# A change to a kernel

A Trainium2 kernel in Tile. Each change is traced through the code before it is run; then its result is given, and at the end why.

## The inputs

From the reference program:

~~~python
D_MODEL = 1024
BATCH = 1
SEQ = 1024
DEPTH = 2
GRID_W = 64
CTX_LEN = 256
N_EVEN = (DEPTH + 1) // 2
N_ODD = DEPTH // 2
N_MOD = 6
EPS = 1e-6
ROPE_THETA = 10000.0
BLOCK = 128
NEG_INF = -1e30
CONV_A_DIM = D_MODEL // 2
CONV_A_WIDTH = 31
WIN_HEADS = 8
WIN_KV_HEADS = 2
WIN_HEAD_DIM = 64
WINDOW = 128
LRU_DIM = D_MODEL // 2
LRU_BLOCKS = 8
LRU_BLOCK_DIM = LRU_DIM // LRU_BLOCKS
LRU_CONV_WIDTH = 4
LRU_C = 8.0
MLA_HEADS = 8
MLA_Q_RANK = 384
MLA_KV_RANK = 256
MLA_NOPE = 64
MLA_ROPE = 32
MLA_V = 64
FFN_DIM = 2816
FFN_CONV_WIDTH = 3
AB_IN = 2 * CONV_A_DIM + (WIN_HEADS + 2 * WIN_KV_HEADS) * WIN_HEAD_DIM
AB_OUT = CONV_A_DIM + WIN_HEADS * WIN_HEAD_DIM
CD_IN = 2 * LRU_DIM + MLA_Q_RANK + MLA_KV_RANK + MLA_ROPE
CD_OUT = LRU_DIM + MLA_HEADS * MLA_V
kernel_name = "hybrid_prefix_dit_block"
~~~

The reference program's inputs, by name, type and shape:

~~~text
x: float32 [1, 1024, 1024]
c: float32 [1, 1024]
ctx: float32 [1, 256, 1024]
c_ctx: float32 [1024]
w_mod: float32 [2, 1024, 6144]
b_mod: float32 [2, 6144]
norm_g: float32 [2, 4, 1024]
ffn_w_up: float32 [2, 1024, 5632]
ffn_conv_w: float32 [2, 3, 2816]
ffn_conv_b: float32 [2, 2816]
ffn_w_down: float32 [2, 2816, 1024]
ab_w_in: float32 [1, 1024, 1792]
a_conv_w: float32 [1, 31, 512]
a_conv_b: float32 [1, 512]
a_ln_g: float32 [1, 512]
a_ln_b: float32 [1, 512]
b_sink: float32 [1, 8]
ab_w_out: float32 [1, 1024, 1024]
cd_w_in: float32 [1, 1024, 1696]
lru_conv_w: float32 [1, 2, 4, 512]
lru_conv_b: float32 [1, 2, 512]
lru_gate_w: float32 [1, 2, 2, 8, 64, 64]
lru_gate_b: float32 [1, 2, 2, 512]
lru_lambda: float32 [1, 2, 512]
mla_q_norm: float32 [1, 384]
mla_w_uq: float32 [1, 384, 768]
mla_kv_norm: float32 [1, 256]
mla_w_ukv: float32 [1, 256, 1024]
cd_w_out: float32 [1, 1024, 1024]
~~~

## The kernel

This version passes the check below. Parts that the changes do not touch are left out, as marked.

~~~python
from collections import deque
from contextlib import ExitStack, contextmanager
import numpy as np
import concourse.bass as bass
import concourse.tile as tile
from concourse import mybir
from concourse._compat import with_exitstack
from concourse.masks import make_identity
F32 = mybir.dt.float32
F32R = mybir.dt.float32r
AF = mybir.ActivationFunctionType
ALU = mybir.AluOpType
AX = mybir.AxisListType
PSUM = bass.MemoryType.PSUM
DRAM = bass.MemoryType.DRAM
D = 1024
SEQ = 1024
CTX = 256
FF = 2816
NF = FF // 128
EPS = 1e-6
TOK = (512, 512, 256)
OFF = (0, 512, 1024)
GRP = 3
W3 = 1
YV = 2.5
YC = 30.0
YP2 = 18.0
LAGC = 2
GRPS = 3, 3, 3, 3, 3, 3, 1, 3
SQB = 3
P0W = "V"
YR = 6.0
YP = 18.0
YL = 1.5, 1.0, 1.5
YM = 3.0
YM0 = 4.0
YF = 6.0
O0 = "G"
MS = ((0, 5), (1, 1), (1, 0), (1, 2), (1, 4), (1, 3), (1, 5)), ()
PTAPS = 8
WS = {"p0": P0W, "o0": O0, "f0": "GV", "c0": "GV", "p1": "GV", "m1": "G", "o1": "V", "f1": "G"}
PB0 = 4
LAG0 = 3
PT0 = 5
E0 = "VSV"
PROJ0 = "g0 g1 q0 g2 q1 g3 k q23".split()
CY = 7.0
VS = (2, 2, 2, 2, 3, 3, 3, 3, 1, 1)
# ... lines 50 to 55 stand in the diff
YU = 14.0
PACE = 2.3
N0 = "SG"
QE0 = "VGG"
LY = (2.0, 1.0, 1.0, 2.0, 1.0, 1.0)
GY = 30.0, 4.0
DH = "s"
DL = "s"
QE00 = "GVV"
KE = "VV"
LY0 = 10.0
PROJ1 = "cxkgr"
ORD0 = "BABABABABB"
PO1 = (), ("n+++++nn",)
PO0 = (), (), ()
PU0 = (), (), ()
LNT = "GVV"
LNS = (), ("n+++++++", "V"), ("n+++++++", "V")
TQ = ()
GL = ()
XTS = 1
YRL = 3.0
Y0L = 1.0
TE = "VGVGVGVV"
TC = 4
YB = {2: 0, 5: 1.5}
YBL = 1.0
YBP = {2: 0, 5: 2.0}
YXO = 2.0
TH = 1
OR0 = ()
GO0 = 0, 1, 2
YPO = 0, 1
U2 = 0, 1
PU1 = (), ("n+++++nn",)
@with_exitstack
def tile_backbone(ctx: ExitStack, tc: tile.TileContext, a: dict, out: bass.AP):
    nc = tc.nc
    V, S, G, T = nc.vector, nc.scalar, nc.gpsimd, nc.tensor
    DQ = {"s": nc.sync, "a": nc.scalar, "g": nc.gpsimd}
    cst = ctx.enter_context(tc.tile_pool(name="cst", bufs=1))
    pgp = ctx.enter_context(tc.tile_pool(name="pgp", bufs=24))
    wrp = ctx.enter_context(tc.tile_pool(name="wrp", bufs=2))
    wgp = ctx.enter_context(tc.tile_pool(name="wgp", bufs=2))
    wmp = [None]
    tp = ctx.enter_context(tc.tile_pool(name="tp", bufs=2))
# ... lines 102 to 110 left out
    def nm(s):
        uid[0] += 1
        return f"{s}{uid[0]}"
    psum_pools(mm=4)
# ... lines 115 to 126 left out
    ph = [None]
# ... lines 128 to 144 left out
    def spawn(gen, key="norm"):
        flows.setdefault(key, deque()).append([gen, 0.0])
# ... lines 147 to 162 left out
    def interleave(x, y, order):
        for o in order:
            next(x if o == "A" else y, None)
        for z in (x, y):
            for _ in z:
                pass
    def bank():
        return psum["mm"].tile([128, 512], F32, tag="mm", name=nm("mm"))
# ... lines 171 to 174 left out
    def ptmp(shape, dt, s, bufs):
        return ph[0].tile(shape, dt, tag=s, name=nm(s), bufs=bufs)
# ... lines 177 to 183 left out
    def gcopy(dst, src):
        G.tensor_scalar(dst, src, 1.0, 1.0, ALU.mult, ALU.mult)
    def norm1(e, dst, src, sc):
        if e == "S":
            S.mul(dst, src, sc)
        else:
            (G if e == "G" else V).tensor_scalar(dst, src, sc, 1.0, ALU.mult, ALU.mult)
    def f32(ap):
        return ap.bitcast(F32)
# ... lines 193 to 220 left out
    at = {}
# ... lines 222 to 226 left out
    def params(r, st):
        n = 0
        for key, ap in rows[r]:
            nc.scalar.dma_start(st[n:n + ap.shape[0]], ap)
            n += ap.shape[0]
        yield 6.0
        ps = bank()
        T.transpose(ps[:, 0:n], st[0:n], ident[0:n, 0:n])
# ... lines 235 to 242 left out
    def load_w(src, nk, m=128):
        raw = rawp[0].tile([128, 8, 128], F32, tag="wr", name=nm("wr"), **({} if rawp[0] is wrp else {"bufs": 3}))
        nc.sync.dma_start(raw[:, 0:nk, 0:m], src)
        return raw
    def split_w(raw, nk=8, m=128, pages=False, pool=None, **kw):
        hi, lo = (page([128, 8, 128], F32R, x) if pages else (pool or wgp).tile([128, 8, 128], F32R, tag=x, name=nm(x), **kw) for x in ("wh", "wl"))
        S.copy(hi[:, 0:nk, 0:m], raw[:, 0:nk, 0:m])
        e = WS[ws[0]]
        wn[0] += 1
        (G if e[wn[0] % len(e)] == "G" else V).tensor_sub(lo[:, 0:nk, 0:m], raw[:, 0:nk, 0:m], f32(hi[:, 0:nk, 0:m]))
        return hi, lo
    third = [0, 0]
    def wcol(w, c0, m=128, pool=None, **kw):
        third[1] += 1
        if third[0] and third[1] % 3 == 0:
            pool, kw = ph[0], {"bufs": third[0]}
        nk = w.shape[0] // 128
        return split_w(load_w(w[:, c0:c0 + m].rearrange("(k p) m -> p k m", p=128), nk, m), nk, m, pool=pool, **kw)
    def gemm(ps, w, xh, xl, order=None):
        n = len(xh)
        order = order or range(n)
        for i, k in enumerate(order):
            wh, wl = w[0][:, k], w[1][:, k]
            T.matmul(ps, wh, xh[k], start=i == 0, stop=False)
            T.matmul(ps, wh, xl[k], start=False, stop=False)
            T.matmul(ps, wl, xh[k], start=False, stop=i == n - 1)
        pump(n * max(256, ps.shape[1]) / 800.0)
    def split(src, hi, lo):
        r = S.copy(hi, src)
        V.tensor_sub(lo, src, f32(hi))
        return r
    sc = cst.tile([128, 8, 32], F32, name="sc")
    G.memset(sc, 0.0)
# ... lines 276 to 279 left out
    def mods(l, idx, pre=None, pool=None):
        w = 512 if pre else (256 if pool else 128)
        def load(n, q):
            raw = (pool or wmp[0]).tile([128, 4, w], F32, tag="wm", name=nm("wm"), bufs=2)
            c0 = idx * D + n * w
            nc.sync.dma_start(raw, a["w_mod"][l, q * 512:q * 512 + 512, c0:c0 + w].rearrange("(k p) m -> p k m", p=128))
            return raw
        def fin(ps, n):
            t = tmp(w)
            (S.copy if pool else V.tensor_copy)(t, ps)
            yield YF
            pr = bank()
# ... lines 292 to 295 left out
        if pre:
            pss = [bank(), bank()]
# ... lines 298 to 307 left out
        for n in range(nn):
            ps = bank()[:, 0:w]
# ... lines 310 to 316 left out
    def mods_v(l, idx):
        nv, w = (1 if l and idx > 1 else 2), 256
        raws = deque()
        def load(i):
            raw = wmp[0].tile([128, w], F32, tag="wm", name=nm("wm"), bufs=2)
            n, k = divmod(i, 8)
            nc.sync.dma_start(raw, a["w_mod"][l, k * 128:k * 128 + 128, idx * D + n * w:idx * D + n * w + w])
            raws.append(raw)
        load(0)
        for i in range(32):
# ... lines 327 to 329 left out
            raw, (n, k) = raws.popleft(), divmod(i, 8)
            if k == 0:
                acc = wmp[0].tile([128, nv, w], F32, tag="wa", name=nm("wa"), bufs=1)
            for v in range(nv):
                if k == 0:
                    V.tensor_scalar(acc[:, v], raw, sc[:, k, v:v + 1], None, ALU.mult)
                else:
                    V.scalar_tensor_tensor(acc[:, v], raw, sc[:, k, v:v + 1], acc[:, v], ALU.mult, ALU.add)
# ... lines 338 to 340 left out
            pr = bank()
# ... lines 342 to 353 left out
    def mod_pages(l, idx):
        res = []
        for k in range(8):
            res.append(page([128, 1024], F32, "wm"))
# ... lines 358 to 363 left out
    def rstd_y(acc, n, d):
        nt = n // 128
        pc = bank()
        for t in range(nt):
            for i, s in enumerate(acc):
                T.matmul(pc[:, t:t + 1], s[:, t * 128:t * 128 + 128], ones[:, 0:1], start=i == 0, stop=i == len(acc) - 1)
        st = tp.tile([128, 3, 4], F32, tag="rst", name=nm("rst"), bufs=3)
        v, y, q = (st[:, j, 0:nt] for j in range(3))
        V.tensor_scalar(v, pc[:, 0:nt], 1.0 / d, EPS, ALU.mult, ALU.add)
        V.tensor_scalar(y.bitcast(I32), v.bitcast(I32), -0.5, 1597463007.0, ALU.mult, ALU.add)
        for _ in range(3):
# ... lines 375 to 384 left out
    def rstd_b(dg, n):
        pb = bank()[:, 0:n]
        T.matmul(pb, ones, dg.rearrange("p t m -> p (t m)"), start=True, stop=True)
        return pb
    class Sq:
        def __init__(self, n, plan="n+++++++", eng="G"):
            self.n, self.acc, self.plan, self.eng, self.i = n, [], plan, V if eng == "V" else G, 0
        def add(self, src):
# ... lines 393 to 396 left out
            if new:
                self.acc.append(t)
            else:
                self.eng.tensor_add(self.acc[-1], t, self.acc[-1])
    def rstd(sq, d, res, yr=YR):
        dg = rstd_a(sq.acc, sq.n, d)
        yield yr
        res.append(rstd_b(dg, sq.n))
    def prenorm(l, g, xs, si, gi, hs, sq=None, dg=None, yb=0):
# ... lines 406 to 416 left out
        h = acts(g, 8, F32R, "hh"), acts(g, 8, F32R, "hl")
        for i in range(8):
# ... lines 419 to 424 left out
            else:
                S.activation(t, t, AF.Identity, bias=sh)
                S.copy(h[0][i], t)
                G.tensor_sub(h[1][i], t, f32(h[0][i]))
# ... lines 429 to 431 left out
    def postnorm(l, g, ys, sq, gi, xs, nx=None, yb=0):
# ... lines 433 to 435 left out
        for i in range(8):
            t = tmp(n)
            V.scalar_tensor_tensor(t, ys[i], mcol(l, gi, i, g), r[0], ALU.mult, ALU.mult)
            (G if yb and i in GL else V).tensor_add(xs[i], xs[i], t)
# ... lines 440 to 444 left out
    def update(l, g, ys, sq, gi, after=None, store=True, nxt=None, hs=None, plan=()):
# ... lines 446 to 462 left out
    def x_store(g, xs, after=None):
# ... lines 464 to 467 left out
    def x_new(g):
        w = 2 if g < 2 else 4
        xpages[g] = [page([128, w, TOK[g]], F32, "x") for _ in range(8 // w)]
        return [xpages[g][i // w][:, i % w] for i in range(8)]
    def x_load(g, after=None):
# ... lines 473 to 477 left out
    def x_raw(g):
# ... lines 479 to 481 left out
        for t in range(TOK[g] // 128):
            r = page([128, D], F32, "xr")
            nc.sync.dma_start(r, src[t0 + t * 128:t0 + t * 128 + 128])
            raws.append(r)
        return raws
    def x_in(g, raws):
        xs, sq = x_new(g), Sq(TOK[g])
        for i in range(8):
            ps = bank()
            for t, r in enumerate(raws):
                T.transpose(ps[:, t * 128:t * 128 + 128], r[:, i * 128:i * 128 + 128], ident)
            (S.copy if i % 2 else V.tensor_copy)(xs[i], ps[:, 0:TOK[g]])
# ... lines 494 to 502 left out
    def outproj(w, cat, g, make, plan=lambda g: (), order=None):
        n = TOK[g]
        ys, sq = make(g), Sq(n, *plan(g))
        for o in range(8):
            wt = wcol(w, o * 128)
            ps = bank()[:, 0:n]
            gemm(ps, wt, *cat[g], order)
            last = S.copy(ys[o], ps)
# ... lines 511 to 514 left out
    CW, UW = SEQ + 15 + CTX, SEQ + 15 + CTX + 30
    COFF = (0, 512, SEQ + 15)
    def mixer0(hs, nxt, xs0):
        w = a["ab_w_in"][0]
        pc = ph[0]
        rcos, rsin = pc.tile([128, 1024], F32, name="rcos", bufs=1), pc.tile([128, 1024], F32, name="rsin", bufs=1)
        protr = pc.tile([128, 3, 128], F32R, name="protr", bufs=1)
        with tc.tile_pool(name="m0a", bufs=1) as pa:
            prep = proj0(hs, w, pa, rcos, rsin, protr, xs0)
        psum_side("big", 2)
        cat = Lazy()
        with tc.tile_pool(name="m0b", bufs=1) as pb:
            attn0(pb, *prep, cat)
        ws[0] = "o0"
        with tc.tile_pool(name="m0o", bufs=8 * len(YPO)) as po:
            for i, g in enumerate(GO0):
                if i < 2:
                    spawn(cat.load(GO0[i + 1]), "cat")
                ys, sq, last = outproj(a["ab_w_out"][0], cat, g, (lambda g: [po.tile([128, 512], F32, tag="y", name=nm("y")) for _ in range(8)]) if g in YPO else (lambda g: acts(g, 8, F32, "y")), lambda g: PO0[g], range(7, -1, -1) if g in OR0 else None)
                drain("cat")
# ... lines 535 to 539 left out
    def proj0(hs, w, pa, rcos, rsin, protr, xs0):
        def conv(i, U):
# ... lines 542 to 544 left out
            S.activation(A, U[:, 15:15 + CW], AF.Identity, scale=wc(15), bias=cols("acb", i))
# ... lines 546 to 548 left out
            for c in range(nch):
                for k in pt[c::nch]:
                    P = pa.tile([128, CW], F32, tag="cp", name=nm("cp"), bufs=2)
                    G.tensor_scalar(P, U[:, k:k + CW], wc(k), 1.0, ALU.mult, ALU.mult)
                    if B is not None:
                        G.tensor_add(P, P, B)
                    B = P
# ... lines 556 to 562 left out
        st = pa.tile([128, CW], F32, tag="cp", name=nm("par"), bufs=2)
        for r in range(1, 5):
            spawn(params(r, st[:, r * 128 - 128:r * 128]), "par")
# ... lines 566 to 570 left out
        def glu(i):
            U = pa.tile([128, UW], F32, tag="u", name=nm("u"), bufs=2)
            for o in (0, SEQ + 15, UW - 15):
                G.memset(U[:, o:o + 15], 0.0)
            wt = wcol(w, 512 + i * 128)
            for g in range(3):
                ps = bank()[:, 0:TOK[g]]
# ... lines 578 to 582 left out
            for g in range(3):
                ps = bank()[:, 0:TOK[g]]
# ... lines 585 to 591 left out
        def kvproj():
# ... lines 593 to 595 left out
            wk, wv = wcol(w, 1536), wcol(w, 1664)
            for g in range(3):
                n = TOK[g]
                ps = bank()[:, 0:n]
                gemm(ps, wk, *hs[g])
                if g < 2:
                    kh, kl = tmp(dt=F32R), tmp(dt=F32R)
                    split(ps, kh, kl)
                else:
                    V.tensor_copy(KFC[:, 0], ps)
                p2 = bank()[:, 0:n]
                gemm(p2, wv, *hs[g])
                S.copy(VF[:, OFF[g]:OFF[g] + n] if g < 2 else KFC[:, 1], p2)
                if g < 2:
                    pp = bank()
# ... lines 611 to 616 left out
        def kstack(kv):
            for src, (h0, l0) in ((KF, KH[kv]), (KFC[:, 0], (KH[2][:, kv, 0], KH[2][:, kv, 1]))):
                p0 = 64 * kv
                src = src[p0:p0 + 64]
                for q0 in (p0, 64 - p0):
                    S.copy(h0[q0:q0 + 64], src)
                for q0 in (0, 64):
                    (V if KE[kv] == "V" else G).tensor_sub(l0[q0:q0 + 64], src, f32(h0[p0:p0 + 64]))
        def vstack(VP, VC):
            for g in range(3):
                nt = TOK[g] // 128
                vs = VF[:, OFF[g]:OFF[g] + 512] if g < 2 else KFC[:, 1]
                pt = bank()
                for t in range(nt):
                    T.transpose(pt[:, t * 128:t * 128 + 128], vs[:, t * 128:t * 128 + 128], ident)
                S.copy(VC if g == 2 else VP[:, g * 512:g * 512 + 512], pt[:, 0:TOK[g]])
        def qstack(i, res):
            QX = [V if e == "V" else G for e in (QE0 if i else QE00)]
            RAW = [(page([128, 1024], F32R, "sraw"), ptmp([128, 256], F32R, "srawc", 4)) for _ in range(2)]
            ROT = [page([128, 1024], F32R, "srot") for _ in range(2)]
            res[i] = RAW, ROT
            for g in range(3):
# ... lines 639 to 642 left out
                for j in range(2):
                    p0 = 64 * j
                    S.copy(dst[j][p0:p0 + 64], src[p0:p0 + 64])
                    QX[0].tensor_sub(dst[j][64 - p0:128 - p0], src[p0:p0 + 64], f32(dst[j][p0:p0 + 64]))
                yield 4.0
                if g < 2:
                    pp = bank()
# ... lines 650 to 656 left out
                    for j in range(2):
                        p0 = 64 * j
                        r = ROT[j][:, OFF[g]:OFF[g] + n]
                        S.copy(r[p0:p0 + 64], m1[p0:p0 + 64])
# ... lines 661 to 663 left out
        def stacks():
            KH.extend([page([128, 1024], F32R, "k") for _ in range(2)] for _ in range(2))
            KH.append(page([128, 2, 2, 256], F32R, "kc"))
            spawn(qstack(0, qs), "q")
            kstack(0)
        def qproj(*ii):
            wts = [wcol(w, 1024 + i * 128) for i in ii]
            for g in range(3):
                for i, wt in zip(ii, wts):
                    ps = bank()[:, 0:TOK[g]]
# ... lines 674 to 679 left out
        for k, step in enumerate(PROJ0):
            if 1 <= k <= 3:
                spawn(mods(0, 1 + k, None, pa), "bg")
            if step[0] == "g":
                glu(int(step[1]))
            elif step[0] == "q":
                qproj(*(int(q) for q in step[1:]))
# ... lines 687 to 692 left out
    def attn0(pc, KH, KC, vstack, kstack, qstack, qs, cat):
        msk = pc.tile([128, 1152], F32, name="msk")
        nc.scalar.dma_start(msk, a["win_mask"])
        sink = pc.tile([128, 8], F32, name="sink")
        nc.scalar.dma_start(sink, a["b_sink"].to_broadcast([128, 8]))
        nsink = pc.tile([128, 8], F32, name="nsink")
        V.tensor_scalar_mul(nsink, sink, -1.0)
        cath, catl = [[], [], []], [[], [], []]
        def load(g):
# ... lines 702 to 707 left out
            e = V if LNT[g] == "V" else G
# ... lines 709 to 712 left out
            pm = bank()[:, 0:n]
# ... lines 714 to 723 left out
            for i in range(4):
                S.activation(cs[i], cs[i], AF.Silu, scale=cols("alg", i), bias=cols("alb", i))
# ... lines 726 to 728 left out
            for i in range(4):
# ... lines 730 to 732 left out
                S.copy(h4[i], cs[i])
                G.tensor_sub(l4[i], cs[i], f32(h4[i]))
            cat[g] = h4 + cath[g], l4 + catl[g]
        cat.load = load
        def scores(i, b, RAW, ROT, res):
            kv = i // 2
            pair = pc.tile([128, 1282], F32, tag="p", name=nm("p"), bufs=PB0).rearrange("p (j n) -> p j n", j=2)
            mx = pc.tile([128, 2], F32, tag="mx", name=nm("mx"), bufs=4)
            nmx = pc.tile([128, 2], F32, tag="nmx", name=nm("nmx"), bufs=4)
            den = pc.tile([128, 2], F32, tag="den", name=nm("den"), bufs=4)
            ss = []
            for j in range(2):
# ... lines 745 to 759 left out
                if j == 0:
                    gcopy(pair[:, :, n], sink[:, 2 * i:2 * i + 2])
                    res += [[pair[:, j] for j in range(2)], kt]
                V.tensor_tensor_reduce(out=pair[:, j, 0:n], in0=s[:, 512 - nw:768], in1=mk, op0=ALU.add, op1=ALU.max, scale=1.0, scalar=-3.0e38, accum_out=mx[:, j:j + 1])
# ... lines 764 to 766 left out
            for j in range(2):
                S.activation(pair[:, j, 0:n + 1], pair[:, j, 0:n + 1], AF.Exp, bias=nmx[:, j:j + 1], accum_out=den[:, j:j + 1])
                yield
            V.reciprocal(den, den)
            for j in range(2):
                norm1(N0[j], pair[:, j, 0:n], pair[:, j, 0:n], den[:, j:j + 1])
        pos = {}
        def pv(i, b, ps, kt, ofs, g):
            v0 = 64 * (i // 2)
            if ofs == 0:
                pos[i, g] = bank()
            po = pos[i, g]
            prev = None
            def mms():
                ks, pts = prev
                for k, t in enumerate(ks):
                    src, o = (VP, t * 128 + v0) if t < 8 else (VC, t * 128 - 1024 + v0)
                    for j in range(2):
                        T.matmul(po[64 * j:64 * j + 64, ofs:ofs + 128], src[:, o:o + 64], pts[:, k * 256 + j * 128:k * 256 + j * 128 + 128], start=t == kt[0], stop=t == 9)
            for o in range(0, len(kt), 2):
                ks = kt[o:o + 2]
                pt = bank()
# ... lines 789 to 791 left out
                pts = pc.tile([128, 512], F32, tag="pt", name=nm("pt"), bufs=PT0)
                n = 256 * len(ks)
                {"S": S.copy, "V": V.tensor_copy, "G": gcopy}[E0[o // 2]](pts[:, 0:n], pt[:, 0:n])
# ... lines 795 to 800 left out
            if ofs + 128 == TOK[g]:
                split(po[:, 0:TOK[g]], cath[g][i], catl[g][i])
        VC = pc.tile([128, 256], F32, name="vc")
        VP = page([128, 1024], F32, "vp")
        vstack(VP, VC)
        pend = deque(iter(()) for _ in range(LAG0))
        for i in range(4):
# ... lines 808 to 814 left out
            for b in range(10):
# ... lines 816 to 820 left out
                if b == 1 and i == 3:
                    spawn(load(0), "cat")
                res = []
                interleave(scores(i, b, RAW, ROT, res), pend.popleft(), ORD0)
                pend.append(pv(i, b, res[0], res[1], (b % 4) * 128, g))
                pump(4.0)
            drain("q")
        for p in pend:
            for _ in p:
                pass
        drain("cat")
# ... lines 832 to 838 left out
    def rot_w(dst, src):
        d = dst.rearrange("p k (a b c) -> p k a b c", a=2, b=2)
        s = src.rearrange("p k (a b c) -> p k a b c", a=2, b=2)
        for k in range(dst.shape[1]):
            G.tensor_scalar(d[:, k, :, 0], s[:, k, :, 1], -1.0, 1.0, ALU.mult, ALU.mult)
            gcopy(d[:, k, :, 1], s[:, k, :, 0])
    def lru_setup(pc):
        GW = [page([128, 8, 128], F32, "gw") for _ in range(2)]
        for d in range(2):
            G.memset(GW[d], 0.0)
# ... lines 849 to 852 left out
        e, z, z2, p = (pc.tile([128, 8], F32, name=nm("sp"), tag=f"sp{q}", bufs=1) for q in range(4))
        S.activation(e, lam, AF.Abs)
        S.activation(e, e, AF.Exp, scale=-1.0)
# ... lines 856 to 866 left out
        sp = pc.tile([128, 2, 8], F32, name="sp8", bufs=1)
        V.tensor_scalar(sp[:, 0], p, 8.0, None, ALU.mult)
        V.tensor_scalar(sp[:, 1], p, -8.0, None, ALU.mult)
        tiny = pc.tile([128, 1], F32, name="tiny", bufs=1)
        V.memset(tiny, 1e-34)
        return GW, sp, tiny
    def lru(todo, x5, GW, sp, tiny, done):
# ... lines 874 to 876 left out
        def taps(i):
            XB = x5("xb", 1)
            for o in (0, 1027, 1286):
                G.memset(XB[:, o:o + 3], 0.0)
# ... lines 881 to 884 left out
            for d in range(2):
                x = x5("xc", 4)[:, 0:XW]
                XC.append(x)
# ... lines 888 to 896 left out
        for i in range(4):
# ... lines 898 to 902 left out
            R, I, TT = ([x5(n, 2)[:, 0:XW] for _ in range(2)] for n in ("r", "i", "tt"))
            for d in range(2):
# ... lines 905 to 907 left out
                for q, dst in ((0, R[d]), (1, I[d])):
                    for g in range(3):
                        ps = bank()[:, 0:TOK[g]]
                        T.matmul(ps, GW[d][:, q * 4 + i], seg(x, g), start=True, stop=True)
                        last = S.activation(seg(dst, g), ps, AF.Sigmoid, bias=cols("lgb", (d * 2 + q) * 4 + i))
                    yield LY[1]
                G.tensor_mul(I[d], I[d], x)
            for d in range(2):
                c0 = d * 4 + i
                last = gate(S.activation(TT[d], R[d], AF.Tanh, scale=sp[:, 0, c0:c0 + 1]), last)
            if i + 1 in todo:
                XN = yield from taps(i + 1)
            yield LY[2]
            for d in range(2):
                c0 = d * 4 + i
                gate(S.activation(R[d], R[d], AF.Exp, scale=sp[:, 1, c0:c0 + 1]), last)
            A2 = XC
            for d in range(2):
                last = S.activation(A2[d], R[d], AF.Square)
                V.scalar_tensor_tensor(TT[d], A2[d], 1.0, TT[d], ALU.add, ALU.mult)
            yield LY[3]
            for d in range(2):
                gate(S.activation(TT[d], TT[d], AF.Sqrt, bias=tiny), last)
            yield LY[4]
            for d in range(2):
                V.tensor_mul(TT[d], TT[d], I[d])
                st = (lambda t, p, q: t[:, p:q][:, ::-1]) if d else (lambda t, p, q: t[:, p:q])
                V.tensor_tensor_scan(st(A2[d], 1027, XW), st(R[d], 1027, XW), st(TT[d], 1027, XW), 0.0, ALU.mult, ALU.add)
                init = A2[d][:, 1027:1028] if d else A2[d][:, XW - 1:XW]
                V.tensor_tensor_scan(st(A2[d], 0, 1024), st(R[d], 0, 1024), st(TT[d], 0, 1024), init, ALU.mult, ALU.add)
                yield LY[5]
            G.tensor_add(A2[0][:, 0:1024], A2[0][:, 0:1024], A2[1][:, 0:1024])
            DQ[DH].dma_start(hsd[:, i], A2[0][:, 0:1024])
            done(i, "h")
    def mixer1(hs, nxt):
        pc = ph[0]
        w = a["cd_w_in"][0]
        tab = pc.tile([128, 1024], F32, name="tab", bufs=1)
        nc.scalar.dma_start(tab[64:96], a["rope2_s"][64:96])
        nc.scalar.dma_start(tab[96:128], a["rope2_c"][96:128])
        KR = pc.tile([128, 1280], F32, name="kr", bufs=1)
        G.memset(KR[64:128], 0.0)
        G.memset(KR[96:97, 0:SEQ], -1.0)
        wv = []
        psum_side("ca", 1)
# ... lines 953 to 959 stand in the diff
                if g < 1:
                    spawn(cat.load(1), "cat")
                ys, sq, last = outproj(a["cd_w_out"][0], cat, g, lambda g: acts(g, 8, F32, "y") if g else [po.tile([128, 512], F32, tag="y", name=nm("y")) for _ in range(8)], lambda g: PO1[g])
                drain("cat")
                spawn(update(1, g, ys, sq, 2, last, True, (1, 3, 4), nxt, PU1[g]))
            pumping[0] = True
            while (1, 0) not in posted:
                advance(flows["norm"])
            pumping[0] = False
    def proj1(hs, w, pa, tab, KR, wv):
        def x5(s, n):
            return pa.tile([128, 1289], F32, tag=s, name=nm(s), bufs=n)
        def normed(nt, gs, c0, dst, key, d):
            drain("nrm")
            sq = [Sq(TOK[g]) for g in gs]
            for i in range(nt):
                wt = wcol(w, c0 + i * 128)
                for g in gs:
                    n = TOK[g]
                    ps = bank()[:, 0:n]
                    gemm(ps, wt, *hs[g])
                    t = tmp(n)
                    V.tensor_copy(t, ps)
                    nc.sync.dma_start(dst[:, i, OFF[g]:OFF[g] + n], t)
                    sq[g].add(t)
            def fin():
                yield KY[0]
                for g in gs:
                    n = TOK[g]
                    r = []
                    yield from rstd(sq[g], d, r)
                    for i in range(nt):
                        t = tmp(n)
                        nc.sync.dma_start(t, dst[:, i, OFF[g]:OFF[g] + n])
                        V.scalar_tensor_tensor(t, t, cols(key, i), r[0], ALU.mult, ALU.mult)
                        nc.sync.dma_start(dst[:, i, OFF[g]:OFF[g] + n], t)
                    yield KY[1]
            spawn(fin(), "nrm")
        def gated(i, key):
            ready.setdefault(i, set()).add(key)
            if len(ready[i]) < 2:
# ... lines 1001 to 1015 left out
        def p_xb():
            for gs in ((0, 1), (2,)):
                for i in range(4):
                    wt = wcol(w, i * 128)
                    for g in gs:
                        n = TOK[g]
                        ps = bank()[:, 0:n]
# ... lines 1023 to 1027 left out
                        todo.add(i)
        def p_cq():
            normed(3, (0, 1), 1024, cqd, "qn", 384)
        def p_kv():
            normed(2, (0, 1, 2), 1408, kvd, "kvn", 256)
        def p_kr():
            wkr = load_w(w[:, 1664:1696].rearrange("(k p) m -> p k m", p=128), 8, 32)
            stg = wrp.tile([128, 8, 128], F32, tag="wr", name=nm("stg"))
            G.memset(stg[:, :, 0:64], 0.0)
            gcopy(stg[:, :, 96:128], wkr[:, :, 0:32])
            rot_w(stg[:, :, 64:96], wkr[:, :, 0:32])
            wt = split_w(stg)
            for g in range(3):
                n = TOK[g]
                ps = bank()[:, 0:n]
                gemm(ps, wt, *hs[g])
                sl = slice(OFF[g], OFF[g] + n)
                if g < 2:
                    t = tmp(n)
                    t2 = tmp(n)
                    V.tensor_mul(t[64:96], ps[64:96], tab[64:96, sl])
                    V.tensor_mul(t2[64:96], ps[96:128], tab[96:128, sl])
                    V.tensor_add(KR[64:96, sl], t[64:96], t2[64:96])
                else:
                    V.tensor_copy(KR[96:128, sl], ps[96:128])
        def p_gt():
            for i in range(4):
                if i == VW:
                    raw = wrp.tile([128, 8, 128], F32, tag="wr", name=nm("wr"))
                    src = a["mla_w_ukv"][0].rearrange("(k p) (h t m) -> t p k h m", p=128, t=2, m=64)
                    for k in range(2):
                        nc.sync.dma_start(raw[:, 4 * k:4 * k + 4].rearrange("p a (h m) -> p (a h) m", m=64), src[1, :, k])
                    wv.extend(split_w(raw, pages=True))
                wt = wcol(w, 512 + i * 128)
                for g in range(2):
                    ps = bank()
                    gemm(ps, wt, *hs[g])
                    t = tmp()
                    S.activation(t, ps, AF.Gelu_apprx_tanh)
                    DQ[DL].dma_start(cld[:, i, OFF[g]:OFF[g] + 512], t)
                gated(i, "g")
        for p in PROJ1:
# ... lines 1070 to 1076 stand in the diff
            n = TOK[g]
            h, l = acts(g, 2, F32R, "kvh"), acts(g, 2, F32R, "kvl")
            for i in range(2):
                t = tmp(n)
                nc.sync.dma_start(t, kvd[:, i, OFF[g]:OFF[g] + n])
                last = split(t, h[i], l[i])
                if g == GK:
                    after = last
            ckv.append((h, l))
        NK = 3
        K = []
        for _ in range(NK):
            kh, kl, kc = page([128, 1024], F32R, "kh"), page([128, 1024], F32R, "kl"), pc.tile([128, 2, 256], F32R, tag="kc", name=nm("kc"), bufs=NK)
            if not K:
                split(KR[64:128, 0:SEQ], kh[64:128], kl[64:128])
                split(KR[64:128, SEQ:], kc[64:128, 0], kc[64:128, 1])
            else:
                for dst, src in zip((kh, kl, kc), K[0]):
                    gcopy(dst[64:128], f32(src[64:128]))
            K.append((kh, kl, kc))
        cq, cqp = [], [[page([128, 1024], F32R, nm_) for nm_ in ("cqh", "cql")] for _ in range(3)]
        for g in range(2):
            sl = slice(OFF[g], OFF[g] + 512)
            for i in range(3):
                t = tmp()
                nc.sync.dma_start(t, cqd[:, i, sl])
                split(t, cqp[i][0][:, sl], cqp[i][1][:, sl])
            cq.append(([c[0][:, sl] for c in cqp], [c[1][:, sl] for c in cqp]))
        def kseg(h, g):
            kh, kl, kc = K[h % NK]
            return (kh[:, OFF[g]:OFF[g] + 512], kl[:, OFF[g]:OFF[g] + 512]) if g < 2 else (kc[:, 0], kc[:, 1])
        wuq = a["mla_w_uq"][0].rearrange("(k p) (h m) -> h p k m", p=128, m=96)
# ... lines 1109 to 1134 stand in the diff
            G.tensor_sub(lo, raw, f32(hi))
            return hi, lo
        def w_load(h):
            rk = None
            if h % 2 == 0:
                rk = wrp.tile([128, 8, 128], F32, tag="wr", name=nm("wr"))
                for k in range(2):
                    nc.sync.dma_start(rk[:, k].rearrange("p (h m) -> p h m", h=2), wukv[0, :, k, h:h + 2])
            raw = load_w(wuq[h], 3, 96)
            yield
            wk = split_s(rk[:, 0:2], "wk", None if h else after) if rk is not None else None
            stg = wrp.tile([128, 8, 128], F32, tag="wr", name=nm("stg"))[:, 0:3]
            gcopy(stg[:, :, 0:64], raw[:, 0:3, 0:64])
            gcopy(stg[:, :, 96:128], raw[:, 0:3, 64:96])
            rot_w(stg[:, :, 64:96], raw[:, 0:3, 64:96])
            W[h] = wk, split_s(stg, "wq", None if h else after)
            yield
        def k_piece(h, g):
            ps = bank()[:, 0:TOK[g]]
            gemm(ps, W[h][0], *ckv[g])
            for j in range(2):
                kh, kl = kseg(h + j, g)
                S.copy(kh[0:64], ps[64 * j:64 * j + 64])
                V.tensor_sub(kl[0:64], ps[64 * j:64 * j + 64], f32(kh[0:64]))
        def q_piece(h, g):
            if g == 0:
                Q[h] = [page([128, 1024], F32R, "q") for _ in range(3)]
            sl = slice(OFF[g], OFF[g] + 512)
            ps = bank()
            gemm(ps, W[h][1], *cq[g])
            q, t, t2 = tmp(), tmp(), tmp()
            S.copy(q, ps)
            V.tensor_mul(t[64:96], q[64:96], tab[64:96, sl])
            V.tensor_mul(t2[64:96], q[96:128], tab[96:128, sl])
            V.tensor_add(q[64:96], t[64:96], t2[64:96])
            yield
            qh, ql, qc = (x[:, sl] for x in Q[h])
            S.copy(qh, q)
            V.tensor_sub(qc, q, f32(qh))
            G.tensor_sub(ql, q, f32(qh))
            yield
        def guard(h, g):
            qh, ql, _ = Q[h]
            kh, _, kc = K[h % NK]
            mt = pc.tile([128, 4, 3], F32, tag="mt", name=nm("mt"), bufs=2)
# ... lines 1180 to 1182 left out
                    ps = psum["sx"].tile([128, 512], F32, tag="sx", name=nm("sx"))
                    T.matmul(ps, qh[0:96, q0:q0 + 128], kh[0:96, 512 * s:512 * s + 512], start=True, stop=True)
                    V.tensor_reduce(out=mt[:, b, s:s + 1], in_=ps, op=ALU.max, axis=AX.X)
                    yield
                if b % 2 == 0:
                    pc_ = psum["sx"].tile([128, 512], F32, tag="sx", name=nm("sx"))
                T.matmul(pc_[:, 256 * (b % 2):256 * (b % 2) + 256], qh[:, q0:q0 + 128], kc[:, 0], start=True, stop=True)
                if b % 2:
                    V.tensor_reduce(out=mt[:, b - 1:b + 1, 2], in_=pc_.rearrange("p (b n) -> p b n", b=2), op=ALU.max, axis=AX.X)
                    yield
            mm_ = pc.tile([128, 4], F32, tag="mm4", name=nm("mm4"), bufs=2)
            V.tensor_reduce(out=mm_, in_=mt, op=ALU.max, axis=AX.X)
            yield
            ps = bank()
            T.transpose(ps[0:4, 0:128], mm_, ident)
            m4 = pc.tile([4, 128], F32R, tag="m4", name=nm("m4"), bufs=2)
            V.tensor_copy(m4, ps[0:4, 0:128])
            for b in range(4):
                q0 = OFF[g] + b * 128
                nc.sync.dma_start(f32(ql[96:97, q0:q0 + 128]), f32(m4[b:b + 1]))
            guarded.add((h, g))
        def lead(h):
            while now[0] < h - 1:
                yield
            if h % 2 == 0:
                for g in range(3):
                    k_piece(h, g)
                    yield
            yield from q_piece(h, 0)
            yield from guard(h, 0)
            yield from q_piece(h, 1)
            if h < 7:
                yield from w_load(h + 1)
            yield from guard(h, 1)
        def leads():
            yield from w_load(0)
            for h in range(8):
                yield from lead(h)
        def head(h, g):
            qh, ql, qc = (x[:, OFF[g]:OFF[g] + 512] for x in Q[h])
            kh, kl, kc = K[h % NK]
# ... lines 1224 to 1231 stand in the diff
                    a_, b_ = kh[:, t * 128:t * 128 + 128], kl[:, t * 128:t * 128 + 128]
                    T.matmul(st, b_[0:96], qh[0:96], start=True, stop=False)
                    T.matmul(st, a_[0:96], qh[0:96], start=False, stop=False)
                    T.matmul(st, a_[0:97], ql[0:97], start=False, stop=True)
                else:
                    a_, b_ = kc[:, 0, (t - 8) * 128:(t - 7) * 128], kc[:, 1, (t - 8) * 128:(t - 7) * 128]
                    T.matmul(st, b_, qh, start=True, stop=False)
# ... lines 1239 to 1247 stand in the diff
                yield
            for t in range(10 - PVD, 10, 2):
# ... lines 1250 to 1262 stand in the diff
        psum_pools(sx=2, st=2, po=2, mm=2)
        v_all(side)
        tail = iter(())
        done = 0.0
        for h in range(8):
            now[0] = h
            if h % 2 == 0:
                att[h // 2] = page([128, 1024], F32, "att")
            for g in range(2):
                while (h, g) not in guarded:
                    next(side, None)
                cur = head(h, g)
# ... lines 1275 to 1280 stand in the diff
                        next(side, None)
                    pump(1.2)
                tail = cur
        for _ in tail:
            pass
        drain("mul")
        psum_pools(mm=4)
        psum_side("big", 2)
        cat = Lazy()
        def load(g):
            sl = slice(OFF[g], OFF[g] + 512)
            ch, cl = acts(g, 8, F32R, "ch"), acts(g, 8, F32R, "cl")
            for i in range(8):
                t = tmp()
                nc.sync.dma_start(t, cld[:, i, sl] if i < 4 else attd[:, i - 4, sl])
                S.copy(ch[i], t)
                G.tensor_sub(cl[i], t, f32(ch[i]))
                if g and i % 2:
                    yield 3.0
            cat[g] = ch, cl
        cat.load = load
        spawn(load(0), "cat")
        drain("cat")
        return cat
    wdd = drp.tile([NF, 2, 128, 8, 128], F32, name="wdd")
    def ffn(l, zp, hs, gs, early=None, done=None, tail=None):
        wu, wd = a["ffn_w_up"][l], a["ffn_w_down"][l]
        ctxp = gs == (2,)
        n = CTX if ctxp else SEQ
        ys = {}
        sqs = {g: Sq(TOK[g]) for g in gs}
        if tail is not None:
            sqs[gs[-1]] = Sq(TOK[gs[-1]], *TQ)
        zs, wds = {}, {}
        lastup = None
        def cv(dst, srcs, k, d):
            for i, src in enumerate(srcs):
                o = i * 512
                m = min(512, n - o) if len(srcs) > 1 else n
                lo, hi = max(0, o - d), min(n, o + m - d)
                V.scalar_tensor_tensor(dst[:, lo:hi], src[:, lo + d - o:hi + d - o], k, dst[:, lo:hi], ALU.mult, ALU.add)
# ... lines 1322 to 1327 left out
        def glu(j, ps, pu):
            nonlocal lastup
            ga = zp.tile([128, n], F32, tag="ga", name=nm("ga"), bufs=2)
            for i, p in enumerate(ps):
                S.activation(ga[:, i * 512:i * 512 + p.shape[1]], p, AF.Identity, scale=cols(f"fcw{l}", NF + j), bias=cols(f"fcb{l}", j))
# ... lines 1333 to 1339 left out
            split(ga, zh, zl)
            zs[j] = (zh, zl)
        def up(j):
            wts = weights(j)
            pss = [bank2() for _ in range(2)]
# ... lines 1345 to 1349 left out
        def up2():
            w0 = weights(0)
            p0 = [bank2() for _ in range(2)]
            for half in range(2):
                gemm(p0[half][:, 0:512], w0[half], *hs[0])
            w1 = weights(1, ph[0])
            p1 = [[bank()] for _ in range(2)]
# ... lines 1357 to 1361 left out
            for half in range(2):
                p1[half].append(bank())
                gemm(p1[half][1], w1[half], *hs[1])
            glu(1, *p1)
        def down(j0, j1):
            for j in range(j0, j1):
                wds[j] = split_w(load_w(wd[j * 128:j * 128 + 128].rearrange("p (o m) -> p o m", m=128), 8), pool=ph[0])
# ... lines 1369 to 1371 left out
            for g in gs:
# ... lines 1373 to 1377 left out
                for c in range(8):
                    ps = bank()[:, 0:TOK[g]]
                    for j in range(j0, j1):
                        wh, wl = wds[j][0][:, c], wds[j][1][:, c]
                        zh, zl = (z[:, o:o + TOK[g]] for z in zs[j])
                        T.matmul(ps, wh, zh, start=j == j0, stop=False)
                        T.matmul(ps, wh, zl, start=False, stop=False)
                        T.matmul(ps, wl, zh, start=False, stop=j == j1 - 1)
                    pump((j1 - j0) * TOK[g] / 800.0)
                    if j0 == 0:
                        S.copy(ys[g][c], ps)
# ... lines 1389 to 1399 left out
        if ctxp:
            sums = [bank2() for _ in range(2)]
            def up_c(j):
                wts = weights(j)
                ps = bank()
# ... lines 1405 to 1407 left out
            def down_c(j):
                wh, wl = wdl.popleft()
                zh, zl = zs[j]
                for c in range(8):
                    ps = sums[c // 4][:, c % 4 * 256:c % 4 * 256 + 256]
                    T.matmul(ps, wh[:, c], zh, start=j == 0 and c % 2 == 0, stop=False)
                    T.matmul(ps, wh[:, c], zl, start=False, stop=False)
                    T.matmul(ps, wl[:, c], zh, start=False, stop=j == NF - 1 and c % 2 == 1)
                pump(8 * 256 / 800.0)
            wdl = deque()
            def parts(j):
                w = [ph[0].tile([128, 8, 128], F32R, tag=x, name=nm(x)) for x in ("wh", "wl")]
                for q in range(2):
                    nc.sync.dma_start(f32(w[q]), wdd[j, q])
                wdl.append(w)
            for j in range(NF):
                if j >= LAGC - 1:
                    parts(j - LAGC + 1)
# ... lines 1426 to 1428 left out
            for j in range(NF - LAGC, NF):
                if j + 1 < NF:
                    parts(j + 1)
                down_c(j)
            ys[2] = acts(2, 8, F32, "acc")
            for c in range(8):
                S.copy(ys[2][c], sums[c // 4][:, c % 4 * 256:c % 4 * 256 + 256])
# ... lines 1436 to 1452 left out
    def x_out(g, xs):
        for t in range(TOK[g] // 128):
            o = page([128, D], F32, "xo")
            for hh in range(2):
                ps = bank()
                for i in range(4):
                    T.transpose(ps[:, i * 128:i * 128 + 128], xs[hh * 4 + i][:, t * 128:t * 128 + 128], ident)
                (S.copy if hh else V.tensor_copy)(o[:, hh * 512:hh * 512 + 512], ps)
            nc.sync.dma_start(out[0, OFF[g] + t * 128:OFF[g] + t * 128 + 128], o)
    def tail_out(l, g, gi, zp):
        nt = TOK[g] // 128
        _, after = yield
        xs = x_load(g, after)
        xt, gy, pg = [], [], [[], []]
        def turn_x():
            yield 4.0
            for t in range(nt):
                xt.append(page([128, D], F32, "xt"))
                for hh in range(2):
                    ps = bank()
                    for i in range(4):
                        T.transpose(ps[:, i * 128:i * 128 + 128], xs[hh * 4 + i][:, t * 128:t * 128 + 128], ident)
                    (S.copy if hh or XTS else V.tensor_copy)(xt[t][:, hh * 512:hh * 512 + 512], ps)
                yield 4.0
        def turn_y(hh, t, ps):
            for i in range(4):
                T.transpose(ps[:, i * 128:i * 128 + 128], gy[hh * 4 + i][:, t * 128:t * 128 + 128], ident)
            pg[hh].append(ps)
        spawn(turn_x(), "tail")
        while True:
# ... lines 1483 to 1487 left out
            gy.append(gp[:, c % 2])
# ... lines 1489 to 1496 left out
        for t in range(nt):
            turn_y(1, t, bank())
        n = 0
        for t in range(nt):
            for hh in range(2):
# ... lines 1502 to 1504 left out
                else:
                    tt = tmp()
                    S.activation(tt, pg[hh][t], AF.Identity, scale=y[:, t:t + 1])
                    G.tensor_add(x, tt, x)
# ... lines 1509 to 1513 left out
    def phase(name, n):
        return tc.tile_pool(name=name, bufs=n)
# ... lines 1516 to 1532 left out
    with tc.tile_pool(name="m0", bufs=3) as ph[0]:
# ... lines 1534 to 1544 left out
    with tc.tile_pool(name="f0", bufs=GRP) as ph[0]:
        with tc.tile_pool(name="z0", bufs=GRP + 1) as zp, tc.tile_pool(name="wmp", bufs=2) as wmp[0]:
# ... lines 1547 to 1551 left out
        with tc.tile_pool(name="z0c", bufs=GRP + 1) as zp, tc.tile_pool(name="wmp", bufs=2) as wmp[0]:
# ... lines 1553 to 1559 left out
    with tc.tile_pool(name="m1", bufs=2) as ph[0]:
        mixer1(h1, nxt)
    ws[0] = "f1"
    with tc.tile_pool(name="f1", bufs=GRP) as ph[0], tc.tile_pool(name="z1", bufs=GRP + 1) as zp:
# ... lines 1564 to 1567 left out
def _consts():
# ... lines 1569 to 1571 left out
    def tab(dim):
# ... lines 1573 to 1586 left out
    c64, s64 = tab(64)
    c32, s32 = tab(32)
# ... lines 1589 to 1628 left out
~~~

## The check

Each version is built for the chip and then run in the instruction-level simulator with its race detector on. The run must end, and the outputs must be finite and agree with the reference within bounds. A version can fail by a data race, a semaphore race, a deadlock, NaN or inf, wrong values, a read of memory that it has not written, or a refusal by the build. The simulator fills memory that was never written with NaN and refuses most reads of bytes that still belong to an earlier tile. Tile gives a tile its slot at its first write; tiles of one tag take their slots in the order in which the code first writes them, while other ready work may be reordered; a deadlock over slots is found when the kernel is built. The race detector takes semaphore waits and drains, with what follows from them, as order. Queue order serves between TensorE's matmuls and transposes, except in the row-tile case below; on another engine it does not order a compute instruction's write after an earlier compute instruction's read, whatever the distance. It also counts as data races, when nothing orders them, two engines on one PSUM bank and 32-partition quadrant, reads included; two matmuls from different row tiles of one tiling mode into one bank and quadrant; and two Pool instructions in which different Q7 cores both read or both write the same 16 partitions, the cores being counted from each operand's start partition. A wait on an engine's compute instruction covers its earlier compute instructions. Most reads of SBUF or PSUM bytes last written under another tensor's name are refused, padding included.

## Change 1, to the kernel above

~~~diff
--- before.py
+++ after.py
@@ -50,6 +50,8 @@
 GK = 1
 PVD = 4
 PB1 = 6
+PVV = 3, 7
+V2 = (), (), (0, 1), (2,), (3, 4), (5,), (6, 7), (8,), (9,), ()
 VW = 3
 KY = 3.0, 8.0
 CW0 = 2
@@ -953,7 +955,7 @@
         with tc.tile_pool(name="m1a", bufs=1) as pa:
             proj1(hs, w, pa, tab, KR, wv)
         with tc.tile_pool(name="m1b", bufs=1) as pb:
-            cat = mla(pb, tab, KR, wv)
+            cat = mla(pb, tab, KR, wv, lambda: pc.tile([128, 1280], F32, name="kr", bufs=1))
         ws[0] = "o1"
         with tc.tile_pool(name="m1o", bufs=8) as po:
             for g in range(2):
@@ -1070,7 +1072,7 @@
             {"x": p_xb, "c": p_cq, "k": p_kv, "r": p_kr, "g": p_gt}[p]()
         drain("lru")
         drain("nrm")
-    def mla(pc, tab, KR, wv):
+    def mla(pc, tab, KR, wv, again):
         ws[0] = "m1"
         ckv = []
         for g in range(3):
@@ -1109,26 +1111,30 @@
         wukv = a["mla_w_ukv"][0].rearrange("(k p) (h t m) -> t p k h m", p=128, t=2, m=64)
         scale = float(96 ** -0.5)
         Q = {}
-        VA = pc.tile([128, 10, 4, 3, 64], F32, name="va")
-        for t in range(10):
-            G.memset(VA[:, t, :, 1], 1.0)
+        VA = [[pc.tile([128, 10, 3, 64], F32R, name=f"va{x}{i}") for x in "hl"] for i in range(2)]
+        for v in VA:
+            for x in range(2):
+                for t in range(10):
+                    G.memset(f32(v[x][:, t, 1]), 1.0 - x)
+        def v_tile(t, hf):
+            g, o = t // 4, (t % 4) * 128
+            ps = bank()[:, 0:256]
+            for k in range(2):
+                rh, rl = (x[:, 4 * k + 2 * hf:4 * k + 2 * hf + 2].rearrange("p a m -> p (a m)") for x in wv)
+                ch, cl = ckv[g][0][k][:, o:o + 128], ckv[g][1][k][:, o:o + 128]
+                T.matmul(ps, ch, rh, start=k == 0, stop=False)
+                T.matmul(ps, ch, rl, start=False, stop=False)
+                T.matmul(ps, cl, rh, start=False, stop=k == 1)
+            for j in range(2):
+                split(ps[:, 128 * j:128 * j + 128].rearrange("p (b m) -> p b m", b=2), *(v[:, t, ::2] for v in VA[j]))
         E = pc.tile([128, 128], F32R, name="gd")
         G.memset(f32(E), 0.0)
         G.memset(f32(E[96:97]), -1.0)
         def v_all(side):
-            wh, wl = wv
             for t in range(10):
                 for _ in range(VS[t]):
                     next(side, None)
-                g, o = t // 4, (t % 4) * 128
-                ps = bank()
-                for k in range(2):
-                    rh, rl = (x[:, 4 * k:4 * k + 4].rearrange("p a m -> p (a m)") for x in (wh, wl))
-                    ch, cl = ckv[g][0][k][:, o:o + 128], ckv[g][1][k][:, o:o + 128]
-                    T.matmul(ps, ch, rh, start=k == 0, stop=False)
-                    T.matmul(ps, ch, rl, start=False, stop=False)
-                    T.matmul(ps, cl, rh, start=False, stop=k == 1)
-                (S.copy if t % 2 else V.tensor_copy)(VA[:, t, :, ::2], ps.rearrange("p (a b m) -> p a b m", b=2, m=64))
+                v_tile(t, 0)
         def split_s(raw, key, after=None):
             hi, lo = (pc.tile([128, raw.shape[1], 128], F32R, tag=key + x, name=nm(key), bufs=1) for x in "hl")
             gate(S.copy(hi, raw), after)
@@ -1224,8 +1230,11 @@
             po = psum["po"].tile([128, 512], F32, tag="po", name=nm("po"))
             P = []
             def pv(t):
-                v = VA[:, t, h // 2, h % 2:h % 2 + 2].rearrange("p b m -> p (b m)")
-                T.matmul(po, v, P[t], start=t == 0, stop=t == 9)
+                lo, hi = P[t]
+                vh, vl = (v[:, t, h % 2:h % 2 + 2].rearrange("p b m -> p (b m)") for v in VA[h // 2 % 2])
+                T.matmul(po, vh, hi, start=t == 0, stop=False)
+                T.matmul(po, vl, hi, start=False, stop=False)
+                T.matmul(po, vh, lo, start=False, stop=t == 9)
             for t in range(10):
                 st = psum["st"].tile([128, 512], F32, tag="st", name=nm("st"))
                 if t < 8:
@@ -1239,9 +1248,14 @@
                     T.matmul(st, a_, qh, start=False, stop=False)
                     T.matmul(st, a_, qc, start=False, stop=False)
                     T.matmul(st, E, ql, start=False, stop=True)
-                p = pc.tile([128, 512], F32, tag="p", name=nm("p"), bufs=PB1)
+                if t % 2 == 0:
+                    pair = wgp.tile([128, 8, 128], F32R, tag="wl" if t % 4 else "wh", name=nm("ph")).rearrange("p (t a) m -> p t (a m)", t=2)
+                p, hi, lo = raw[step[0] % 3], pair[:, t % 2], pc.tile([128, 512], F32R, tag="p", name=nm("p"), bufs=PB1)
+                step[0] += 1
                 S.activation(p, st, AF.Exp, scale=scale)
-                P.append(p)
+                S.copy(hi, p)
+                (V if t in PVV else G).tensor_sub(lo, p, f32(hi))
+                P.append((lo, hi))
                 if t % 2 and t > PVD:
                     pv(t - PVD - 1)
                     pv(t - PVD)
@@ -1250,13 +1264,15 @@
                 pv(t)
                 pv(t + 1)
                 yield
-            rs = pc.tile([128, 512], F32, tag="rs", name=nm("rs"), bufs=2)
+            rs = pc.tile([128, 512], F32, tag="rs", name=nm("rs"), bufs=1)
             p0 = 64 * (h % 2)
             V.reciprocal(rs[p0:p0 + 64], po[64 - p0:128 - p0])
             yield
             V.tensor_mul(att[h // 2][p0:p0 + 64, OFF[g]:OFF[g] + 512], po[p0:p0 + 64], rs[p0:p0 + 64])
             if h % 2 and g:
                 nc.sync.dma_start(attd[:, h // 2], att[h // 2])
+        raw = again()
+        raw, step = [raw[:, 0:512], raw[:, 512:1024], pc.tile([128, 512], F32, name="praw")], [0]
         W, att, guarded, now = {}, {}, set(), [0]
         side = leads()
         psy[0].close()
@@ -1275,6 +1291,9 @@
                 for t in range(10):
                     next(cur)
                     next(tail, None)
+                    if (h, g) == (4, 0):
+                        for v in V2[t]:
+                            v_tile(v, 1)
                     done += PACE
                     while done >= 1:
                         done -= 1
~~~

### Trace

1. Hunks in order.
- Constants: `PVV = 3, 7` and the ten-entry `V2`.
- `mixer1` passes `again`, which makes a second `[128, 1280]` F32 tile `kr` in `ph[0]`; `mla` takes it.
- `VA`: one F32 tile `[128,10,4,3,64]` becomes four F32R tiles `[128,10,3,64]`. `v_tile(t, hf)` fills head pairs 2hf and 2hf+1 through a `bank()` (`mm`) tile; `v_all` calls it with hf = 0.
- `pv`: three F32R matmuls per key tile instead of one F32 matmul.
- `head`: exponentials go to `raw[step[0] % 3]`, then `hi` in a half of a `wgp` tile and `lo` in tag `p`.
- `rs` drops to one buffer; `praw` is new.
- Main loop: `v_tile(v, 1)` inside head (4, 0).

2. Space in the `m1b` pool. Old `VA` is 10·4·3·64·4 = 30720 bytes per partition; new is 4·10·3·64·4 = 30720. Tag `p` stays 6·2048. `rs` gives back 2048 and `praw` takes 2048. The net change is zero. The `hi` halves use `wgp` tags `wh` and `wl` with the existing shape `[128, 8, 128]` F32R, so no slot grows.

3. Does the second `kr` tile cost 5120 bytes or collide with the first? Both carry `name="kr", bufs=1` in the same pool and no tag. Other single tiles give a name alone while repeated names carry an explicit tag, which fits a tag taken from the name; both then share one slot. The first `KR` is last read by `split(KR[64:128, ...])` in the K loop, written before `again()`. The second is first written by `S.activation(p, ...)`, so it waits for those reads. How a repeated literal name is treated is not visible in the printed lines. No byte of the new tile is read before its exponential: `raw[0]` is 0:512, `raw[1]` is 512:1024, and the remainder is untouched.

4. Values of V. `wv` holds, for each k, four blocks of two heads. `x[:, 4 * k + 2 * hf:4 * k + 2 * hf + 2]` is 256 columns, heads 4hf to 4hf+3. Columns 128j are heads 4hf+2j and the next, so pair 2hf+j goes to `VA[j]`, slots 0 and 2. `pv` takes `VA[h // 2 % 2]`: heads 0,1 and 4,5 use `VA[0]`; heads 2,3 and 6,7 use `VA[1]`. An even head reads slots 0:2 (V, ones), an odd one 1:3 (ones, V), matching `po[64 - p0:128 - p0]` for the sum. The middle slot holds 1.0 in the high tile and 0.0 in the low, from `1.0 - x`. The sum is then ones·hi + 0·hi + ones·lo, which is the full exponential. `start` is on the first high product at t = 0 and `stop` on the last at t = 9, one group per bank.

5. Are the new operands legal? All `pv` and `v_tile` matmul operands are F32R; the stationary slice is 128 contiguous columns and the moving one 512 or 256. The memset through `f32(...)` has the form of `G.memset(f32(E), 0.0)`. `split` reads PSUM with ScalarE, then VectorE with one PSUM input and one SBUF input. The GpSimd subtraction reads `p` and `hi`, both SBUF. In `split`, ScalarE for j = 1 and VectorE for j = 0 read one bank; the Trainium skill's PSUM page calls simultaneous reads a collision, and Tile serialises same-bank accesses of two engines within a tensor.

6. Is `VA` overwritten too early at (4, 0)? The tail is head (3, 1), which reads `VA[1]`. Its loop ended at ten yields; with `PVD` = 4, the next call issues pv 6,7 and the following pv 8,9. These fall at t = 0 and t = 1 of (4, 0). The first refill, `V2[2] = (0, 1)`, comes after `next(tail)` at t = 2. Every old read is already recorded, so the write waits on it as an ordinary write after read.

7. Is each refill written before its reader? Head (4, 0) issues pv 0,1 at t = 5, pv 2,3 at t = 7, pv 4,5 at t = 9, and the rest during (4, 1). Refills: 0,1 at t = 2; 2 at 3; 3,4 at 4; 5 at 5; 6,7 at 6; 8 at 7; 9 at 8. All precede. `V2` lists 0 to 9 once.

8. Slots of `hi` and `lo`. Pairs start at t = 0 `wh`, 2 `wl`, 4 `wh`, 6 `wl`, 8 `wh`. At t = 8 the third `wh` needs pair 0, read at t = 5. Next head t = 0 needs pair 4, read at t = 9; its t = 4 needs pair 8, read by the tail at t = 1; its t = 2 and t = 6 need the older `wl` pairs, read at t = 7 and by the tail at t = 0. `lo`: t = 6 takes slot 0, read at t = 5; next head t = 2 takes that of t = 6, read by the tail at t = 0. Six suffice. The three `raw` regions recur with tracked accesses, since exp, copy and subtraction name the same tiles. With one `rs`, the next reciprocal waits for the earlier multiply.

9. Can keeping `wv` alive until (4, 0) starve the pages? Printed pages: K 6, `cqp` 6, `wv` 2, Q of two heads 6, `att` 1, which is 21 of 24. `acts` and `page` are left out, so the share of `ckv` is unknown; six pages there would exceed 24.

10. Would that be a cycle? Suppose Q[5] must wait for Q[4]. The side runs `q_piece(5, 0)` at t = 0, and the closing `bank()` of `guard(5, 0)` follows near t = 5 or 6, so the last `v_tile` calls stand behind it in tag `mm`. Releasing Q[4] needs only the score matmuls of (4, 1). These need `st` freed by the exponential into `raw`, which takes no `lo` slot. Early pv of (4, 1) read key tiles already refilled and can run, recycling `lo` and pairs. The worst case, pv 6 to 9 of (4, 0) stuck, leaves two `lo` slots rotating, and the last two scores need only `st` and `raw`. On these lines Q[4] can be released, so a stall rather than a closed cycle results, though the scheduler's choice is not visible.

11. Weighing. Values, refills, slots and bytes close. The riskiest new access is the overwrite of `VA[1]`, closed by `next(tail, None)` standing before `V2[t]` with the first refill at t = 2. Page and `mm` pressure at head 4 is the residual risk, as a deadlock; the repeated name is a smaller one. The forecast is a pass.

Verdict before the run: it passes the check (chance of passing: 71 in 100).

### Result

The version passed the check. It also gave the right result on a Trainium2 chip.

## Why change 1 passed

A near version deadlocked:

~~~text
DeadlockException: Deadlock detected!
Tile vah_15571 (needed by I-15593, InstMemset from kernel.py::1118) is waiting for a slot of tag 'vah' (without tag= or offset=, a tile's tag is its name) of pool 'm1b' (bufs=1); all of that tag's slots are held by vah_15569.
Tile val_15572 (needed by I-15603, InstMemset from kernel.py::1118) is waiting for a slot of tag 'val' (without tag= or offset=, a tile's tag is its name) of pool 'm1b' (bufs=1); all of that tag's slots are held by val_15570.
Tile wq2709_15881 (needed by I-15883, InstTensorCopy from kernel.py::1140) is waiting for a slot of tag 'wqh' of pool 'm1b' (bufs=1); all of that tag's slots are held by wq2668_15648.
[cut]
~~~

From that version to this one (the hunks that bear on the fault; 4 others are left out):

~~~diff
--- before.py
+++ after.py
@@ -956,5 +956,5 @@
             proj1(hs, w, pa, tab, KR, wv)
         with tc.tile_pool(name="m1b", bufs=1) as pb:
-            cat = mla(pb, tab, KR, wv)
+            cat = mla(pb, tab, KR, wv, lambda: pc.tile([128, 1280], F32, name="kr", bufs=1))
         ws[0] = "o1"
         with tc.tile_pool(name="m1o", bufs=8) as po:
@@ -1112,5 +1112,5 @@
         scale = float(96 ** -0.5)
         Q = {}
-        VA = [[pc.tile([128, 10, 3, 64], F32R, name="va" + x) for x in "hl"] for _ in range(2)]
+        VA = [[pc.tile([128, 10, 3, 64], F32R, name=f"va{x}{i}") for x in "hl"] for i in range(2)]
         for v in VA:
             for x in range(2):
@@ -1277,4 +1272,6 @@
             if h % 2 and g:
                 nc.sync.dma_start(attd[:, h // 2], att[h // 2])
+        raw = again()
+        raw, step = [raw[:, 0:512], raw[:, 512:1024], pc.tile([128, 512], F32, name="praw")], [0]
         W, att, guarded, now = {}, {}, set(), [0]
         side = leads()
~~~

The easiest place to break was slot sharing through names. The message states the rule: "without tag= or offset=, a tile's tag is its name". The near version named both high tiles `vah` and both low tiles `val` through `"va" + x`, in pool `m1b` with bufs=1. The memset of the second `vah` (I-15593) waited for the slot held by vah_15569, and I-15603 waited likewise for `val`.

The first pair could not be released. Its accessors, `split(..., *(v[:, t, ::2] for v in VA[j]))` and the `pv` matmuls of heads 0, 1, 4 and 5, come later in the code, by the Tile rules a release depends on all accessors, and here they stand behind the waiting memsets: each `v_tile` splits one `mm` bank into both pairs, so the banks are not freed until the second pair has its slots. `f"va{x}{i}"` gives four tags, so all four tiles live together. The `wqh` line is likely a consequence; the list is cut.

The same rule makes `again()` safe. The new `kr` shares the old slot on purpose, and `KR` is last read by the `split(KR[64:128, ...])` lines, written before the first `S.activation(p, st, AF.Exp, scale=scale)`. The refill of `VA` also holds: `next(tail, None)` at t = 0 and 1 issues the old `pv` 6 to 9, before the first `v_tile(v, 1)` at t = 2. The other differences were not run separately.

The trace in hindsight. Steps 4, 6, 7 and 8 decided it; recounted, their refill and slot schedules hold, and the 30720 bytes of step 2 match on both sides. The naming risk was met only for `kr`, in step 3 and again in step 11 as a smaller risk: "How a repeated literal name is treated is not visible". The message now settles that the tag is the name. The trace never asked whether the four `VA` tiles have distinct names, which is the line the near version broke. Steps 9 and 10 rested on left-out `page` and `acts` code and on a guessed timing ("near t = 5 or 6"); the pass settles that Tile found no slot cycle there while building, not the exact page count.

To carry over. When a change makes several untagged tiles in one pool, compare their names: equal names share one tag and its bufs, so with bufs=1 the later tile's first write waits for the earlier tile's last access, and that access must not depend on this write or on work behind it.
